# A change to a kernel

A Trainium2 kernel in Tile. Each change is traced through the code before it is run; then its result is given, and at the end why.

## The inputs

From the reference program:

~~~python
D_MODEL = 2048
BATCH = 1
SEQ = 512
DEPTH = 1
N_MIXERS = 4
MIX_WIDTH = D_MODEL
GROUP_W = MIX_WIDTH // N_MIXERS
S5_CH_PER_GROUP = 16
S5_GROUPS = GROUP_W // S5_CH_PER_GROUP
S5_STATE = 64
S5_DT_MIN = 0.001
S5_DT_MAX = 0.1
POOL_WINDOWS = (2, 4, 8, 16)
POOL_CH = GROUP_W // len(POOL_WINDOWS)
CONV_WIDTH = 31
ATT_HEADS = 8
ATT_HEAD_DIM = GROUP_W // ATT_HEADS
DILATED_PATTERNS = ((128, 1), (512, 4), (2048, 16))
ATT_BLOCK = 128
REL_BUCKETS = 32
REL_MAX_DIST = 2048
MEM_LEN = 256
X_HEADS = 4
X_HEAD_DIM = 128
X_WIDTH = X_HEADS * X_HEAD_DIM
D_FF = 4 * D_MODEL
NORM_EPS = 1e-6
NEG_INF = -1e30
IN_WIDTH = GROUP_W + GROUP_W + 2 * GROUP_W + 3 * GROUP_W
kernel_name = 'hymba_style_multimixer_trunk'
F32 = jnp.float32
~~~

The reference program's inputs, by name, type and shape:

~~~text
x: float32 [1, 512, 2048]
mem: float32 [1, 256, 2048]
rel_bias: float32 [32, 8]
mem_norm_g: float32 [2048]
norm_mix_g: float32 [1, 2048]
w_in: float32 [1, 2048, 3584]
s5_lam_re: float32 [1, 32, 64]
s5_lam_im: float32 [1, 32, 64]
s5_log_dt: float32 [1, 32]
s5_b_re: float32 [1, 32, 64, 16]
s5_b_im: float32 [1, 32, 64, 16]
s5_c_re: float32 [1, 32, 16, 64]
s5_c_im: float32 [1, 32, 16, 64]
s5_d: float32 [1, 512]
s5_w_glu: float32 [1, 512, 512]
pool_w: float32 [1, 4, 128, 128]
pool_scale: float32 [1, 512]
conv_w_dw: float32 [1, 31, 512]
conv_b_dw: float32 [1, 512]
conv_ln_g: float32 [1, 512]
conv_ln_b: float32 [1, 512]
conv_w_pw: float32 [1, 512, 512]
grp_norm_g: float32 [1, 2048]
w_out: float32 [1, 2048, 2048]
norm_x_g: float32 [1, 2048]
w_xq: float32 [1, 2048, 512]
w_xk: float32 [1, 2048, 512]
w_xv: float32 [1, 2048, 512]
w_xo: float32 [1, 512, 2048]
norm_mlp_g: float32 [1, 2048]
w_up: float32 [1, 2048, 8192]
w_down: float32 [1, 8192, 2048]
norm_final_g: float32 [2048]
~~~

## The kernel

This version passes the check below.

~~~python
import math
from contextlib import ExitStack
import numpy as np
import concourse.bass as bass
import concourse.tile as tile
from concourse import mybir
from concourse._compat import with_exitstack
from concourse.masks import make_identity
F32 = mybir.dt.float32
F32R = mybir.dt.float32r
I32 = mybir.dt.int32
AF = mybir.ActivationFunctionType
OP = mybir.AluOpType
AX = mybir.AxisListType
PSUM = bass.MemoryType.PSUM
DRAM = bass.MemoryType.DRAM
P = 128
L = 512
D = 2048
KT = D // P
GW = 512
NG = 4
EPS = 1e-6
NEG = -1e30
HEADS = 8
MEM = 256
XH = 4
DFF = 8192
FC = 8
TAPS = 31
WINS = (2, 4, 8, 16)
PAD = 32
VEC = {}
_n = 0
for _k, _w in (("mix_g", 16), ("mem_g", 16), ("x_g", 16), ("mlp_g", 16), ("fin_g", 16), ("grp_g", 16),
               ("s5_d", 4), ("pool_s", 4), ("b_dw", 4), ("ln_g", 4), ("ln_b", 4), ("w_dw", 4 * TAPS),
               ("corr", 64), ("lam_re", 16), ("lam_im", 16), ("log_dt", 16)):
    VEC[_k] = _n
    _n += _w
NVEC = _n
SIN_C = [(-1.0) ** k * math.pi ** (2 * k + 1) / math.factorial(2 * k + 1) for k in range(8)]
COS_C = [(-1.0) ** k * math.pi ** (2 * k) / math.factorial(2 * k) for k in range(9)]
EXP_C = [1.0 / math.factorial(k) for k in range(9)]
TWO_PI = 6.283185
LOG2E = 1.4426950408889634
LN2_HI = 0.693359375
LN2_LO = 0.6931471805599453 - 0.693359375
@with_exitstack
def trunk(ctx, tc, A, out):
    nc = tc.nc
    V, S, T, G, Q = nc.vector, nc.scalar, nc.tensor, nc.gpsimd, nc.sync
    URGENT = 100000
    def urgent():
        return tc.high_priority(offset=URGENT)
    def pool(name, bufs=1, **kw):
        return ctx.enter_context(tc.tile_pool(name=name, bufs=bufs, **kw))
    cp = pool("consts")
    wa = ExitStack()
    wp = wa.enter_context(tc.tile_pool(name="weights", bufs=1))
    ap = wa.enter_context(tc.tile_pool(name="acts", bufs=1))
    ps = pool("psum", space=PSUM)
    dr = pool("dram", space=DRAM)
    vec = cp.tile([P, NVEC], F32, name="vec")
    with tc.high_priority(offset=2 * URGENT):
        Q.dma_start(vec, A["vec"])
    def vc(key, i=0, n=1):
        o = VEC[key] + i
        return vec[:, o:o + n]
    ident = cp.tile([P, P], F32, name="ident")
    make_identity(nc, ident)
    ones = cp.tile([P, P], F32, name="ones")
    G.memset(ones, 1.0)
    cols = cp.tile([P, 4], F32, name="cols")
    for i, v in enumerate((math.pi / 2, -math.pi / 2, -0.25, -0.5)):
        G.memset(cols[:, i:i + 1], v)
    with tc.high_priority(offset=2 * URGENT):
        S.activation(ones[:, :1], ones[:, :1], AF.Copy)
    half_pi, m_half_pi, m_quarter, m_half = (cols[:, i:i + 1] for i in range(4))
    def psum_mm():
        t = ps.tile([P, L], F32, name="mm", bufs=3)
        return t
    def psum_two():
        return [ps.tile([P, L], F32, name="two", bufs=2) for _ in range(2)]
    def psum_acc():
        t = ps.tile([P, L], F32, name="acc", bufs=1)
        return t
    def psum_sm():
        t = ps.tile([P, L], F32, name="sm", bufs=2)
        return t
    def wload(w, kk):
        n = len(kk) * P
        with urgent():
            wr = wp.tile([P, 1024], F32, name="wr", bufs=2)
            r = wr[:, :n]
            i = 0
            while i < len(kk):
                j = i
                while j + 1 < len(kk) and kk[j + 1] == kk[j] + 1:
                    j += 1
                Q.dma_start(r[:, i * P:(j + 1) * P], w[:, kk[i]:kk[j] + 1].rearrange("p k m -> p (k m)"))
                i = j + 1
            wh = wp.tile([P, 1024], F32R, name="wh", bufs=3)
            wl = wp.tile([P, 1024], F32R, name="wl", bufs=3)
            h, l = wh[:, :n], wl[:, :n]
            S.activation(h, r, AF.Copy)
            V.tensor_tensor(l, r, h.bitcast(F32), op=OP.subtract)
        return h, l
    def mm3(o, wh, wl, xh, xl, start, stop):
        T.matmul(o, wh, xh, start=start, stop=False)
        T.matmul(o, wh, xl, start=False, stop=False)
        T.matmul(o, wl, xh, start=False, stop=stop)
    def gemm(o, w, ks, xh, xl, first=True, last=True, unit=8, pre=None):
        for u in range(0, len(ks), unit):
            kk = ks[u:u + unit]
            h, l = pre if pre and u == 0 else wload(w, kk)
            for i, k in enumerate(kk):
                mm3(o, h[:, i * P:(i + 1) * P], l[:, i * P:(i + 1) * P], xh[k], xl[k],
                    first and u + i == 0, last and u + i == len(ks) - 1)
    def split(src, hname, lname, p, shape, bufs=None):
        kw = {} if bufs is None else {"bufs": bufs}
        h = p.tile(shape, F32R, name=hname, **kw)
        l = p.tile(shape, F32R, name=lname, **kw)
        S.activation(h, src, AF.Copy)
        V.tensor_tensor(l, src, h.bitcast(F32), op=OP.subtract)
        return h, l
    def split_g(src, h, l, g):
        S.activation(h, src, AF.Copy, scale=g)
        V.scalar_tensor_tensor(l, src, g, h.bitcast(F32), op0=OP.mult, op1=OP.subtract)
    def rsqrt(dst, src, scale, eps):
        n = src.shape[1]
        v = cp.tile([P, 4], F32, name="rq_v", bufs=2)
        b = cp.tile([P, 4], I32, name="rq_b", bufs=2)
        t = cp.tile([P, 4], F32, name="rq_t", bufs=2)
        y = cp.tile([P, 4], F32, name="rq_y", bufs=2)
        v, b, t, y = v[:, :n], b[:, :n], t[:, :n], y[:, :n]
        V.tensor_scalar(v, src, scale, eps, op0=OP.mult, op1=OP.add)
        V.tensor_scalar(b, v.bitcast(I32), -0.5, float(0x5F3759DF), op0=OP.mult, op1=OP.add)
        yi = b.bitcast(F32)
        for it in range(3):
            yo = dst if it == 2 else y
            V.tensor_tensor(t, yi, yi, op=OP.mult)
            V.scalar_tensor_tensor(t, t, -0.5, v, op0=OP.mult, op1=OP.mult)
            V.scalar_tensor_tensor(yo, t, 1.5, yi, op0=OP.add, op1=OP.mult)
            yi = yo
    def row_bcast(cols, o, n=L):
        for b in range(n // P):
            T.transpose(o[:, b * P:(b + 1) * P], cols[:, b:b + 1].to_broadcast([P, P]), ident)
    def col_sums(sq, alloc):
        c = alloc()
        for b in range(4):
            T.matmul(c[:, b:b + 1], sq[:, b * P:(b + 1) * P], ones[:, 0:1], start=True, stop=True)
        return c[:, :4]
    def sumsq(tiles):
        acc = cp.tile([P, L], F32, name="sqa", bufs=2)
        for i, t in enumerate(tiles):
            if i == 0:
                S.activation(acc, t, AF.Square)
            else:
                sq = cp.tile([P, L], F32, name="sqt")
                S.activation(sq, t, AF.Square)
                V.tensor_tensor(acc, acc, sq, op=OP.add)
        return acc
    def rs_cols(sq, scale, eps, post=None, alloc=psum_sm):
        c = col_sums(sq, alloc)
        rs = cp.tile([P, 4], F32, name="rs4", bufs=2)
        rsqrt(rs, c, scale, eps)
        if post is not None:
            V.tensor_scalar(rs, rs, post, None, op0=OP.mult)
        return rs
    def rs_psum(sq, scale, eps, post=None, alloc=psum_sm):
        rs = rs_cols(sq, scale, eps, post, alloc)
        o = alloc()
        row_bcast(rs, o)
        return o
    lc = ExitStack()
    pl = lc.enter_context(tc.tile_pool(name="conv", bufs=1, side="left", reuse_waits="tile"))
    rc = ExitStack()
    pa = rc.enter_context(tc.tile_pool(name="s5", bufs=1, side="right", reuse_waits="tile"))
    raw_n = [0]
    def raw():
        n = ("sA", "sA", "sB", "ss", "ss")[raw_n[0] % 5]
        raw_n[0] += 1
        t = pa.tile([P, 1024], F32, name=n, bufs=1 if n == "sB" else 2)
        return t
    sp_n = [0]
    scr = pa.tile([P, 1024], F32, name="scr")
    def sp():
        sp_n[0] += 1
        return scr[:, 16 * sp_n[0] - 16:16 * sp_n[0]]
    def poly(x, coef):
        acc = sp()
        V.tensor_scalar(acc, x, coef[-1], None, op0=OP.mult)
        for c in coef[-2:0:-1]:
            V.scalar_tensor_tensor(acc, acc, c, x, op0=OP.add, op1=OP.mult)
        V.tensor_scalar(acc, acc, coef[0], None, op0=OP.add)
        return acc
    def exp_exact(x):
        xc, kf, r = sp(), sp(), sp()
        ki = sp().bitcast(I32)
        V.tensor_scalar(xc, x, -87.0, 88.0, op0=OP.max, op1=OP.min)
        V.tensor_scalar(ki, xc, LOG2E, None, op0=OP.mult)
        V.tensor_copy(kf, ki)
        V.scalar_tensor_tensor(r, kf, -LN2_HI, xc, op0=OP.mult, op1=OP.add)
        V.scalar_tensor_tensor(r, kf, -LN2_LO, r, op0=OP.mult, op1=OP.add)
        e = poly(r, EXP_C)
        V.tensor_scalar(kf, kf, 127.0, 8388608.0, op0=OP.add, op1=OP.mult)
        V.tensor_copy(ki, kf)
        V.tensor_tensor(e, e, ki.bitcast(F32), op=OP.mult)
        return e
    with tc.high_priority(offset=50000):
        lr, li = vc("lam_re", 0, 16), vc("lam_im", 0, 16)
        dt = exp_exact(vc("log_dt", 0, 16))
        lrdt = sp()
        V.tensor_tensor(lrdt, lr, dt, op=OP.mult)
        mag = pa.tile([P, 16], F32, name="mag")
        V.tensor_copy(mag, exp_exact(lrdt))
        turn = sp()
        V.tensor_tensor(turn, li, dt, op=OP.mult)
        V.tensor_scalar(turn, turn, 1.0 / (2 * math.pi), None, op0=OP.mult)
        ti = sp().bitcast(I32)
        V.tensor_copy(ti, turn)
        fr0, q2 = sp(), sp()
        V.tensor_tensor(fr0, turn, ti, op=OP.subtract)
        thi = pa.tile([P, 16], F32R, name="thi")
        S.activation(thi, fr0, AF.Copy)
        th_h = thi.bitcast(F32)
        th_l = sp()
        V.tensor_tensor(th_l, fr0, th_h, op=OP.subtract)
        V.tensor_tensor(q2, fr0, fr0, op=OP.mult)
        sh = poly(q2, SIN_C)
        V.tensor_tensor(sh, sh, fr0, op=OP.mult)
        ch = poly(q2, COS_C)
        nr, ni, t1, t2, den, fr_, fi_ = sp(), sp(), sp(), sp(), sp(), sp(), sp()
        V.tensor_tensor(t1, sh, sh, op=OP.mult)
        V.tensor_tensor(t1, t1, mag, op=OP.mult)
        V.tensor_scalar(t2, mag, -1.0, None, op0=OP.add)
        V.scalar_tensor_tensor(nr, t1, -2.0, t2, op0=OP.mult, op1=OP.add)
        V.tensor_tensor(t2, sh, ch, op=OP.mult)
        V.scalar_tensor_tensor(ni, t2, 2.0, mag, op0=OP.mult, op1=OP.mult)
        V.tensor_tensor(den, lr, lr, op=OP.mult)
        V.tensor_tensor(t1, li, li, op=OP.mult)
        V.tensor_tensor(den, den, t1, op=OP.add)
        V.reciprocal(den, den)
        V.tensor_tensor(fr_, nr, lr, op=OP.mult)
        V.tensor_tensor(t1, ni, li, op=OP.mult)
        V.tensor_tensor(fr_, fr_, t1, op=OP.add)
        V.tensor_tensor(fr_, fr_, den, op=OP.mult)
        V.tensor_tensor(fi_, ni, lr, op=OP.mult)
        V.tensor_tensor(t1, nr, li, op=OP.mult)
        V.tensor_tensor(fi_, fi_, t1, op=OP.subtract)
        V.tensor_tensor(fi_, fi_, den, op=OP.mult)
        craw = pa.tile([P, 16, 2, 16], F32, name="t1")
        Q.dma_start(craw, A["s5_c"])
        cpr = pa.tile([P, 16, 2, 16], F32, name="cpr")
        ctmp = pa.tile([P, 16, 16], F32, name="cs", bufs=2)
        frb = fr_[:, :, None].to_broadcast([P, 16, 16])
        fib = fi_[:, :, None].to_broadcast([P, 16, 16])
        V.tensor_tensor(cpr[:, :, 0], craw[:, :, 0], frb, op=OP.mult)
        V.tensor_tensor(ctmp, craw[:, :, 1], fib, op=OP.mult)
        V.tensor_tensor(cpr[:, :, 0], cpr[:, :, 0], ctmp, op=OP.subtract)
        V.tensor_tensor(cpr[:, :, 1], craw[:, :, 0], fib, op=OP.mult)
        V.tensor_tensor(ctmp, craw[:, :, 1], frb, op=OP.mult)
        V.scalar_tensor_tensor(cpr[:, :, 1], cpr[:, :, 1], -1.0, ctmp, op0=OP.mult, op1=OP.subtract)
        cbuf = []
        for j in range(4):
            cb = pa.tile([P, 2, P], F32, name=f"cb{j}")
            G.memset(cb, 0.0)
            cbuf.append(cb)
        rot = []
        for n, step, nm in ((16, 32, "rot_a"), (32, 1, "rot_b")):
            it = pa.tile([P, 32], F32, name="it")
            G.iota(it[:, :n], pattern=[[step, n]], base=0, channel_multiplier=0, allow_small_or_imprecise_dtypes=True)
            f = pa.tile([P, 16, n], F32, name=nm)
            k = pa.tile([P, 16, 32], I32, name="t1")
            q = pa.tile([P, 16, 32], F32, name="t2")
            k, q = k[:, :, :n], q[:, :, :n]
            nb = it[:, None, :n].to_broadcast([P, 16, n])
            V.tensor_tensor(f, th_h[:, :, None].to_broadcast([P, 16, n]), nb, op=OP.mult)
            V.tensor_tensor(q, th_l[:, :, None].to_broadcast([P, 16, n]), nb, op=OP.mult)
            V.tensor_copy(k, f)
            V.tensor_tensor(f, f, k, op=OP.subtract)
            V.tensor_tensor(f, f, q, op=OP.add)
            V.tensor_copy(k, f)
            V.tensor_tensor(f, f, k, op=OP.subtract)
            rot.append(f)
    XH_ = [None] * KT
    XL_ = [None] * KT
    def act_tiles(k):
        h = ap.tile([P, L], F32R, name=f"ah{k}")
        l = ap.tile([P, L], F32R, name=f"al{k}")
        return h, l
    rsx = cp.tile([P, L], F32, name="rsx")
    w_first = wload(A["w_in"][0], list(range(8)))
    with urgent():
        for k in range(0, KT, 2):
            wr = raw()
            Q.dma_start(wr, A["xT"][:, k:k + 2].rearrange("p k n -> p (k n)"))
            for i in range(2):
                XH_[k + i], XL_[k + i] = act_tiles(k + i)
                split_g(wr[:, i * L:(i + 1) * L], XH_[k + i], XL_[k + i], vc("mix_g", k + i))
        sx = cp.tile([P, 8], F32, name="sx")
        for i in range(8):
            wr = raw()
            Q.dma_start(wr, A["xtok"][i // 2, :, (i % 2) * 1024:(i % 2 + 1) * 1024])
            S.activation(wr, wr, AF.Square, accum_out=sx[:, i:i + 1])
        ssx = cp.tile([P, 4], F32, name="ssx")
        V.reduce_sum(ssx, sx.rearrange("p (a b) -> p a b", b=2), axis=AX.X)
        rx4 = cp.tile([P, 4], F32, name="rx4")
        rsqrt(rx4, ssx, 1.0 / D, EPS)
        pb = psum_sm()
        row_bcast(rx4, pb)
        S.activation(rsx, pb, AF.Copy)
    def proj(ct, o=None):
        if o is None:
            o = psum_mm()
        gemm(o, A["w_in"][ct], list(range(KT)), XH_, XL_, pre=w_first if ct == 0 else None)
        return o
    yn_d = {}
    YH, YL = [None] * KT, [None] * KT
    def norm_sums(tiles, pre=1.0, alloc=psum_sm):
        return rs_cols(sumsq(tiles), pre * pre / GW, EPS, None if pre == 1.0 else pre, alloc)
    def norm_apply(g, tiles, rs, spill=False, alloc=psum_sm):
        o = alloc()
        row_bcast(rs, o)
        for i, t in enumerate(tiles):
            k = 4 * g + i
            V.tensor_tensor(t, t, o, op=OP.mult)
            if spill:
                d = dr.tile([P, L], F32, name=f"yn{k}")
                G.dma_start(d, t)
                yn_d[k] = d
            else:
                YH[k], YL[k] = act_tiles(k)
                split_g(t, YH[k], YL[k], vc("grp_g", k))
    ya = [None] * 4
    us5 = {}
    def s5_in(c):
        o = proj(c, psum_acc() if c == 0 else None)
        with urgent():
            u = pa.tile([P, L], F32, name="s5u", bufs=2)
            V.tensor_tensor(u, o, rsx, op=OP.mult)
            us5[c] = u
            us5[c, 0], us5[c, 1] = split(u, "s5uh", "s5ul", pa, [P, L])
    st = {}
    b4d = []
    with urgent():
        b4, b4h, b4l = raw(), raw(), raw()
        Q.dma_start(b4, A["s5_b"])
        b4h = b4h.bitcast(F32R)
        S.activation(b4h, b4, AF.Copy)
        V.tensor_tensor(b4l.bitcast(F32R), b4, b4h.bitcast(F32), op=OP.subtract)
        for i, t in enumerate((b4h.bitcast(F32), b4l)):
            d = dr.tile([P, 1024], F32, name=f"b4d{i}")
            G.dma_start(d, t)
            b4d.append(d)
    def s5_load(s):
        b96 = pa.tile([96, 2 * P], F32R, name="b96", bufs=2)
        u96 = pa.tile([96, L], F32R, name="u96", bufs=2)
        sl = slice(32 * (s % 4), 32 * (s % 4) + 32)
        for i in range(3):
            d = slice(32 * i, 32 * i + 32)
            Q.dma_start(b96.bitcast(F32)[d], b4d[i % 2][sl, 256 * (s // 4):256 * (s // 4) + 256])
            Q.dma_start(u96.bitcast(F32)[d], us5[s // 4, i // 2].bitcast(F32)[sl])
        bu = psum_two()
        for r in range(2):
            T.matmul(bu[r], b96[:, r * P:(r + 1) * P], u96, start=True, stop=True)
        st[s, "bu"] = bu
    def s5_trig(s):
        fr = pa.tile([P, L], F32, name="t1")
        g2 = pa.tile([P, L], F32, name="t2")
        V.tensor_tensor(fr.rearrange("p (a b) -> p a b", b=32), rot[0][:, s, :, None].to_broadcast([P, 16, 32]),
                        rot[1][:, s, None, :].to_broadcast([P, 16, 32]), op=OP.add)
        S.activation(g2, fr, AF.Abs, bias=m_quarter)
        S.activation(g2, g2, AF.Abs, bias=m_half)
        ss = pa.tile([P, 2, L], F32, name="ss", bufs=2)
        S.activation(ss[:, 0], g2, AF.Sin, bias=m_half_pi, scale=TWO_PI)
        S.activation(ss[:, 1], g2, AF.Sin, bias=half_pi, scale=-TWO_PI)
        S.activation(fr, fr, AF.Abs)
        S.activation(fr, fr, AF.Abs, bias=m_half)
        cs = pa.tile([P, L], F32, name="cs", bufs=2)
        S.activation(cs, fr, AF.Sin, bias=m_half_pi, scale=TWO_PI)
        st[s, "ss"], st[s, "cs"] = ss, cs
    def s5_in_rot(s):
        ss, bu = st[s, "ss"], st[s, "bu"]
        b = pa.tile([P, 2, L], F32, name="sB")
        for r in range(2):
            V.tensor_tensor(b[:, r], bu[r], ss[:, 1 - r], op=OP.mult)
        st[s, "b"] = b
    def s5_scan(s):
        ss, cs, bu, b = (st[s, k] for k in ("ss", "cs", "bu", "b"))
        a = pa.tile([P, 2, L], F32, name="sA", bufs=2)
        for r in range(2):
            V.tensor_tensor(a[:, r], bu[r], cs, op=OP.mult)
        if s < 15:
            s5_load(s + 1)
        for r in range(2):
            V.tensor_tensor(a[:, r], a[:, r], b[:, 1 - r], op=OP.add)
        for r in range(2):
            V.tensor_tensor_scan(b[:, r], mag[:, s:s + 1].to_broadcast([P, L]), a[:, r], 0.0,
                                 op0=OP.mult, op1=OP.add)
        for r in range(2):
            V.tensor_tensor(a[:, r], b[:, r], cs, op=OP.mult)
        for r in range(2):
            V.tensor_tensor(b[:, r], b[:, r], ss[:, r], op=OP.mult)
        for r in range(2):
            V.tensor_tensor(a[:, r], a[:, r], b[:, 1 - r], op=OP.add)
        st[s, "a"] = a
    def s5_out(s):
        a = st[s, "a"]
        j = s % 4
        if j == 0:
            st["y"] = psum_acc()
        yps = st["y"]
        cb = cbuf[j]
        for hf in range(2):
            sl = slice(64 * hf, 64 * hf + 64)
            o = cb[sl, :, 32 * j + 16 * hf:32 * j + 16 * hf + 16]
            S.activation(o, cpr[sl, s], AF.Copy)
        for r in range(2):
            T.matmul(yps, cb[:, r], a[:, r], start=j == 0 and r == 0, stop=j == 3 and r == 1)
        if j == 3:
            c = s // 4
            y = pl.tile([P, L], F32, name=f"ya{c}")
            V.scalar_tensor_tensor(y, us5[c], vc("s5_d", c), yps, op0=OP.mult, op1=OP.add)
            ya[c] = y
    def s5_gelu(c):
        y = ya[c]
        S.activation(y, y, AF.Gelu_apprx_tanh)
    def s5_glu():
        gh, gl = [], []
        for c in range(0, 4, 2):
            h = pa.tile([P, 2, L], F32R, name="sA", bufs=2)
            l = pa.tile([P, 2, L], F32R, name="ss", bufs=2)
            for i in range(2):
                S.activation(h[:, i], ya[c + i], AF.Copy)
                V.tensor_tensor(l[:, i], ya[c + i], h[:, i].bitcast(F32), op=OP.subtract)
                gh.append(h[:, i])
                gl.append(l[:, i])
        for c in range(4):
            o = psum_mm()
            gemm(o, A["s5_w_glu"][c], list(range(4)), gh, gl)
            t = pa.tile([P, L], F32, name="t1" if c % 2 else "t2")
            S.activation(t, o, AF.Tanh, scale=0.5)
            V.scalar_tensor_tensor(ya[c], t, 1.0, ya[c], op0=OP.add, op1=OP.mult)
        norm_apply(0, ya, norm_sums(ya, 0.5), True)
    wdw = cp.tile([P, 4 * TAPS], F32, name="wdw")
    V.tensor_scalar(wdw, vc("w_dw", 0, 4 * TAPS), 0.5, None, op0=OP.mult)
    hc = [None] * 4
    hps = {}
    def conv_in(c):
        o = proj(12 + c)
        with urgent():
            gt = pl.tile([P, L], F32, name="gt")
            V.tensor_tensor(gt, o, rsx, op=OP.mult)
            S.activation(gt, gt, AF.Tanh, scale=0.5)
        o = proj(8 + c)
        with urgent():
            vt = pl.tile([P, L], F32, name="vt")
            V.tensor_tensor(vt, o, rsx, op=OP.mult)
            hp = pl.tile([P, L + PAD], F32, name="pad", bufs=4)
            G.memset(hp[:, :PAD], 0.0)
            V.scalar_tensor_tensor(hp[:, PAD:], gt, 1.0, vt, op0=OP.add, op1=OP.mult)
        hps[c] = hp
    def conv_dw(cs):
        for c in cs:
            hc[c] = pl.tile([P, L], F32, name=f"hc{c}")
        for j in range(TAPS):
            o = PAD - TAPS + 1 + j
            for c in cs:
                w = wdw[:, c * TAPS + j:c * TAPS + j + 1]
                if j == 0:
                    V.tensor_scalar(hc[c], hps[c][:, o:o + L], w, vc("b_dw", c), op0=OP.mult, op1=OP.add)
                else:
                    V.scalar_tensor_tensor(hc[c], hps[c][:, o:o + L], w, hc[c], op0=OP.mult, op1=OP.add)
    sh_, sl_ = [], []
    def conv_ln():
        s = cp.tile([P, L], F32, name="sqa", bufs=2)
        V.tensor_tensor(s, hc[0], hc[1], op=OP.add)
        V.tensor_tensor(s, s, hc[2], op=OP.add)
        V.tensor_tensor(s, s, hc[3], op=OP.add)
        m = psum_mm()
        T.matmul(m, ones, s, start=True, stop=True)
        for c in range(4):
            V.scalar_tensor_tensor(hc[c], m, -1.0 / GW, hc[c], op0=OP.mult, op1=OP.add)
        o = rs_psum(sumsq(hc), 1.0 / GW, EPS, alloc=psum_mm)
        for c in range(4):
            t = hc[c]
            V.tensor_tensor(t, t, o, op=OP.mult)
            S.activation(t, t, AF.Silu, bias=vc("ln_b", c), scale=vc("ln_g", c))
            h, l = act_tiles(12 + c)
            S.activation(h, t, AF.Copy)
            V.tensor_tensor(l, t, h.bitcast(F32), op=OP.subtract)
            sh_.append(h)
            sl_.append(l)
    yc = []
    def conv_out():
        for c in range(4):
            o = psum_mm()
            gemm(o, A["conv_w_pw"][c], list(range(4)), sh_, sl_)
            t = pl.tile([P, L], F32, name=f"hc{c}")
            S.activation(t, o, AF.Copy)
            yc.append(t)
    yb = []
    def pool_group(g):
        w = WINS[g]
        o = proj(4 + g)
        with urgent():
            u = pl.tile([P, L + PAD], F32, name="pad", bufs=4)
            G.memset(u[:, :PAD], 0.0)
            V.tensor_tensor(u[:, PAD:], o, rsx, op=OP.mult)
        cur, sh, k = u, 1, 0
        while sh < w:
            nxt = pl.tile([P, L + PAD], F32, name="vt" if k % 2 else "gt")
            if sh * 2 < w:
                G.memset(nxt[:, :PAD], 0.0)
            V.tensor_tensor(nxt[:, PAD:], cur[:, PAD:], cur[:, PAD - sh:PAD - sh + L], op=OP.add)
            cur = nxt
            sh *= 2
            k += 1
        V.tensor_tensor(cur[:, PAD:PAD + 16], cur[:, PAD:PAD + 16], vc("corr", 16 * g, 16), op=OP.mult)
        V.scalar_tensor_tensor(cur[:, PAD:], cur[:, PAD:], 1.0 / w, u[:, PAD:], op0=OP.mult, op1=OP.subtract)
        h, l = split(cur[:, PAD:], "pad", "pad", pl, [P, L], bufs=4)
        o2 = psum_sm()
        mm3(o2, wph[:, g], wpl[:, g], h, l, True, True)
        y = pl.tile([P, L], F32, name=f"hc{g}")
        S.activation(y, o2, AF.Copy, scale=vc("pool_s", g))
        yb.append(y)
    def pool_weights():
        wpr = raw()
        Q.dma_start(wpr[:, :L], A["pool_w"])
        h = cp.tile([P, 4, P], F32R, name="wph")
        l = cp.tile([P, 4, P], F32R, name="wpl")
        r = wpr[:, :L].rearrange("p (g m) -> p g m", g=4)
        S.activation(h, r, AF.Copy)
        V.tensor_tensor(l, r, h.bitcast(F32), op=OP.subtract)
        return h, l
    wph, wpl = pool_weights()
    qkv_d = {}
    def qkv(ct):
        o = proj(16 + ct)
        with urgent():
            t = pl.tile([P, L], F32, name="ev")
            if ct < 4:
                V.scalar_tensor_tensor(t, o, -0.125, rsx, op0=OP.mult, op1=OP.mult)
            else:
                V.tensor_tensor(t, o, rsx, op=OP.mult)
            d = dr.tile([P, L], F32, name=f"qkv{ct}")
            G.dma_start(d, t)
        qkv_d[ct] = d
    relp = pa.tile([P, 8], F32, name="relp")
    Q.dma_start(relp, A["rel_bias"])
    oh = pa.tile([P, 640], F32, name="ss", bufs=2)
    Q.dma_start(oh, A["onehot"])
    lgn = pa.tile([8, 640], F32, name="scr")
    Q.dma_start(lgn, A["logn"])
    rb = psum_two()
    for c0, c1 in ((0, 512), (512, 640)):
        T.matmul(rb[c0 // 512][:8, :c1 - c0], relp, oh[:, c0:c1], start=True, stop=True)
    rv = pa.tile([8, 640], F32, name="sB")
    V.scalar_tensor_tensor(rv[:, :512], rb[0][:8], -1.0, lgn[:, :512], op0=OP.mult, op1=OP.subtract)
    V.scalar_tensor_tensor(rv[:, 512:], rb[1][:8, :128], -1.0, lgn[:, 512:], op0=OP.mult, op1=OP.subtract)
    rvd = dr.tile([8, 640], F32, name="rvd")
    Q.dma_start(rvd, rv)
    skew = dr.tile([8, P, 640], F32, name="skew")
    for h in range(8):
        Q.dma_start(skew[h], rvd[h:h + 1].to_broadcast([P, 640]))
    rsm = cp.tile([P, MEM], F32, name="rsm")
    def mem_norm():
        sm = cp.tile([P, 8], F32, name="sm_")
        for i in range(8):
            t = pl.tile([P, L], F32, name="gt" if i % 2 else "vt")
            Q.dma_start(t, A["memtok"][i // 4, :, (i % 4) * L:(i % 4 + 1) * L])
            S.activation(t, t, AF.Square, accum_out=sm[:, i:i + 1])
        ssm = cp.tile([P, 2], F32, name="ssm")
        V.reduce_sum(ssm, sm.rearrange("p (a b) -> p a b", b=4), axis=AX.X)
        rm2 = cp.tile([P, 2], F32, name="rm2")
        rsqrt(rm2, ssm, 1.0 / D, EPS)
        pm = psum_sm()
        row_bcast(rm2, pm, MEM)
        S.activation(rsm, pm[:, :MEM], AF.Copy)
    s5_in(0)
    for g in range(4):
        pool_group(g)
    norm_apply(1, yb, norm_sums(yb), True)
    mem_norm()
    s5_in(1)
    for c in (8, 9, 10, 11, 0, 4):
        qkv(c)
    s5_in(2)
    for c in (1, 5, 2, 6):
        qkv(c)
    s5_in(3)
    for c in range(4):
        conv_in(c)
    with tc.manual_schedule(engines={mybir.EngineType.DVE}):
        with tc.high_priority(offset=50000):
            s5_trig(0)
            s5_load(0)
            s5_trig(1)
            s5_in_rot(0)
            for s in range(16):
                s5_scan(s)
                if s < 14:
                    s5_trig(s + 2)
                if s < 15:
                    s5_in_rot(s + 1)
                if s % 4 == 0 and s:
                    s5_gelu(s // 4 - 1)
                s5_out(s)
            s5_gelu(3)
        conv_dw((0, 1))
        conv_dw((2, 3))
    with tc.high_priority(offset=50000):
        s5_glu()
    for c in (3, 7):
        qkv(c)
    rc.close()
    hx = ExitStack()
    hp_ = hx.enter_context(tc.tile_pool(name="h", bufs=1, side="right", reuse_waits="tile"))
    hres = []
    for c in range(KT):
        t = hp_.tile([P, L], F32, name=f"h{c}")
        Q.dma_start(t, A["xT"][:, c])
        hres.append(t)
    def y_load(k):
        t = pl.tile([P, L], F32, name=("gt", "vt")[k % 2])
        (G if k < 4 else Q).dma_start(t, yn_d[k])
        YH[k], YL[k] = act_tiles(k)
        split_g(t, YH[k], YL[k], vc("grp_g", k))
    def wout(ks, cs=range(KT)):
        for c in cs:
            o = psum_mm()
            gemm(o, A["w_out"][c], ks, YH, YL)
            with urgent():
                V.tensor_tensor(hres[c], o, hres[c], op=OP.add)
    with tc.high_priority(offset=50000):
        for i in range(4, 8):
            y_load(i)
    sb = ExitStack()
    pb_ = sb.enter_context(tc.tile_pool(name="attn", bufs=1, side="left", reuse_waits="tile"))
    yd = []
    def attn_pair(c):
        vt = pb_.tile([P, L], F32, name="vraw")
        Q.dma_start(vt, qkv_d[8 + c])
        vp = psum_sm()
        for b in range(4):
            T.transpose(vp[:, b * P:(b + 1) * P], vt[:, b * P:(b + 1) * P], ident)
        v = pb_.tile([P, L], F32, name="v", bufs=2)
        S.activation(v, vp, AF.Copy)
        k = ap.tile([P, L], F32, name=f"ah{8 + c % 2}")
        Q.dma_start(k, qkv_d[4 + c])
        q = ap.tile([P, L], F32, name=f"ah{10 + c % 2}")
        Q.dma_start(q, qkv_d[c])
        y = pl.tile([P, L], F32, name=f"ya{c}")
        yd.append(y)
        hs = [slice(64 * hd, 64 * hd + 64) for hd in range(2)]
        tb, mx, dn, pr = [], [], [], {}
        for hd in range(2):
            t = pb_.tile([P, L], F32, name="tb", bufs=2)
            Q.dma_start(t, bass.AP(tensor=skew.tensor, offset=skew.offset + (2 * c + hd) * P * 640 + 127,
                                   ap=[[639, P], [1, L]]))
            tb.append(t)
            mx.append(pb_.tile([P, 4], F32, name="mx", bufs=2))
            dn.append(pb_.tile([P, 4], F32, name="dn", bufs=2))
        for grp in ((0, 1), (2,), (3,)):
            sc = psum_two()
            outs = {}
            for a in grp:
                n = P * (a + 1)
                for hd in range(2):
                    o = sc[hd][:, P:n + P] if a == 1 else sc[hd][:, :n]
                    T.matmul(o, q[hs[hd], a * P:(a + 1) * P], k[hs[hd], :n], start=True, stop=True)
                    outs[a, hd] = o
            for hd in range(2):
                for a in grp:
                    n = P * (a + 1)
                    p = pb_.tile([P, n], F32, name=f"p{a}", bufs=2)
                    V.tensor_tensor_reduce(p, outs[a, hd], tb[hd][:, L - n:], 1.0, -NEG, op0=OP.add, op1=OP.min,
                                           accum_out=mx[hd][:, a:a + 1])
                    pr[hd, a] = p
            for hd in range(2):
                for a in grp:
                    S.activation(pr[hd, a], pr[hd, a], AF.Exp, bias=mx[hd][:, a:a + 1], scale=-1.0,
                                 accum_out=dn[hd][:, a:a + 1])
            for hd in range(2):
                for a in grp:
                    V.reciprocal(dn[hd][:, a:a + 1], dn[hd][:, a:a + 1])
                    S.activation(pr[hd, a], pr[hd, a], AF.Copy, scale=dn[hd][:, a:a + 1])
        o = psum_acc()
        for kb in range(4):
            n = P * (4 - kb)
            ph = []
            for hd in range(2):
                pt = psum_sm()
                for a in range(kb, 4):
                    T.transpose(pt[:, (a - kb) * P:(a - kb + 1) * P], pr[hd, a][:, kb * P:(kb + 1) * P], ident)
                t = pb_.tile([P, L], F32, name="pt", bufs=3)
                S.activation(t[:, :n], pt[:, :n], AF.Copy)
                ph.append(t)
            for hd in range(2):
                T.matmul(o[hs[hd], kb * P:], v[:, kb * P + 64 * hd:kb * P + 64 * hd + 64], ph[hd][:, :n],
                         start=kb == 0, stop=kb == 3)
        S.activation(y, o, AF.Copy)
    with tc.high_priority(offset=50000):
        for c in range(4):
            attn_pair(c)
    wout(list(range(4, 8)))
    with tc.high_priority(offset=50000):
        for i in range(4):
            y_load(i)
    wout(list(range(4)), range(10))
    with tc.high_priority(offset=50000):
        conv_ln()
    wout(list(range(4)), range(10, KT))
    with tc.high_priority(offset=50000):
        conv_out()
    sb.close()
    sc_ = ExitStack()
    pc = sc_.enter_context(tc.tile_pool(name="stage_c", bufs=1, side="right", reuse_waits="tile"))
    raw_s = ExitStack()
    pr_ = raw_s.enter_context(tc.tile_pool(name="mem_raw", bufs=1, side="left", reuse_waits="tile"))
    mh, ml = [], []
    with tc.high_priority(offset=20000):
        for k in range(0, KT, 4):
            wr = pr_.tile([P, 1024], F32, name="raw", bufs=3)
            Q.dma_start(wr, A["memT"][:, k:k + 4].rearrange("p k n -> p (k n)"))
            for i in range(0, 4, 2):
                h, l = act_tiles((k + i) // 2)
                for j in range(2):
                    sl = slice(j * MEM, (j + 1) * MEM)
                    split_g(wr[:, (i + j) * MEM:(i + j + 1) * MEM], h[:, sl], l[:, sl], vc("mem_g", k + i + j))
                    mh.append(h[:, sl])
                    ml.append(l[:, sl])
    KH, KL, VH, VL = [], [], [], []
    def mem_k(c):
        o = psum_mm()
        gemm(o[:, :MEM], A["w_xk"][c], list(range(KT)), mh, ml)
        t = pc.tile([P, MEM], F32, name="kvt", bufs=2)
        V.tensor_tensor(t, o[:, :MEM], rsm, op=OP.mult)
        h, l = split(t, f"kh{c}", f"kl{c}", pc, [P, MEM])
        KH.append(h)
        KL.append(l)
    def mem_v(c):
        o = psum_mm()
        gemm(o[:, :MEM], A["w_xv"][c], list(range(KT)), mh, ml)
        t = pc.tile([P, MEM], F32, name="kvt", bufs=2)
        V.tensor_tensor(t, o[:, :MEM], rsm, op=OP.mult)
        vp = psum_sm()
        for b in range(2):
            T.transpose(vp[:, b * P:(b + 1) * P], t[:, b * P:(b + 1) * P], ident)
        h, l = split(vp[:, :MEM], f"vh{c}", f"vl{c}", pc, [P, MEM])
        VH.append(h)
        VL.append(l)
    mem_k(0)
    rs_c = norm_sums(yc)
    mem_k(1)
    mem_k(2)
    norm_apply(2, yc, rs_c)
    mem_k(3)
    rs_d = norm_sums(yd)
    mem_v(0)
    mem_v(1)
    norm_apply(3, yd, rs_d)
    mem_v(2)
    mem_v(3)
    wout(list(range(8, 12)))
    wout(list(range(12, 16)))
    raw_s.close()
    lc.close()
    pq = sc_.enter_context(tc.tile_pool(name="stage_q", bufs=1, side="left", reuse_waits="tile"))
    def h_split(g):
        for k in range(KT):
            XH_[k], XL_[k] = act_tiles(k)
            split_g(hres[k], XH_[k], XL_[k], vc(g, k))
    rsh = cp.tile([P, L], F32, name="rsx")
    with urgent():
        h_split("x_g")
        o = rs_psum(sumsq(hres), 1.0 / D, EPS)
        S.activation(rsh, o, AF.Copy)
    OH, OL = [], []
    for c in range(XH):
        o = psum_mm()
        gemm(o, A["w_xq"][c], list(range(KT)), XH_, XL_)
        qf = pq.tile([P, L], F32, name="qf")
        V.tensor_tensor(qf, o, rsh, op=OP.mult)
        qh, ql = split(qf, "qh", "ql", pq, [P, L], bufs=2)
        sc = psum_two()
        sc4 = [sc[a // 2][:, MEM * (a % 2):MEM * (a % 2) + MEM] for a in range(4)]
        for a in range(4):
            mm3(sc4[a], qh[:, a * P:(a + 1) * P], ql[:, a * P:(a + 1) * P], KH[c], KL[c], True, True)
        mx = pq.tile([P, 4], F32, name="mx", bufs=2)
        dn = pq.tile([P, 4], F32, name="dn", bufs=2)
        for i in range(2):
            V.reduce_max(mx[:, 2 * i:2 * i + 2], sc[i].rearrange("p (b m) -> p b m", b=2), axis=AX.X)
        V.tensor_scalar(mx, mx, -(128.0 ** -0.5), None, op0=OP.mult)
        pr = pq.tile([P, 4, MEM], F32, name="pr", bufs=2)
        for a in range(4):
            S.activation(pr[:, a], sc4[a], AF.Exp, bias=mx[:, a:a + 1], scale=128.0 ** -0.5,
                         accum_out=dn[:, a:a + 1])
        V.reciprocal(dn, dn)
        for a in range(4):
            V.tensor_scalar(pr[:, a], pr[:, a], dn[:, a:a + 1], None, op0=OP.mult)
        po = psum_acc()
        for m in range(2):
            pt = psum_sm()
            for a in range(4):
                T.transpose(pt[:, a * P:(a + 1) * P], pr[:, a, m * P:(m + 1) * P], ident)
            ph, pl = split(pt, "pth", "ptl", pq, [P, L], bufs=2)
            mm3(po, VH[c][:, m * P:(m + 1) * P], VL[c][:, m * P:(m + 1) * P], ph, pl, m == 0, m == 1)
        oh_, ol_ = split(po, f"oh{c}", f"ol{c}", pq, [P, L])
        OH.append(oh_)
        OL.append(ol_)
    for c in range(KT):
        o = psum_mm()
        gemm(o, A["w_xo"][c], list(range(4)), OH, OL)
        with urgent():
            V.tensor_tensor(hres[c], o, hres[c], op=OP.add)
    with urgent():
        h_split("mlp_g")
        o = rs_psum(sumsq(hres), 1.0 / D, EPS)
        rsh2 = cp.tile([P, L], F32, name="rsx")
        S.activation(rsh2, o, AF.Copy)
    sc_.close()
    zc = ExitStack()
    pz = zc.enter_context(tc.tile_pool(name="up", bufs=1, side="left", reuse_waits="tile"))
    xd = {(i, b): dr.tile([P, 1024], F32, name=f"xd{i}{b}") for i in (2, 3, 4, 7) for b in range(2)}
    def h_block(b, dn, j):
        o = psum_sm()
        for i in range(4):
            T.transpose(o[:, i * P:(i + 1) * P], hres[8 * dn + 4 * j + i][:, b * P:(b + 1) * P], ident)
        return o
    for j in range(2):
        sl = slice(j * L, (j + 1) * L)
        for b in range(2):
            xs = pz.tile([P, 8, 256], F32, name="z", bufs=2).rearrange("p a n -> p (a n)")
            x2, x3, x4, x7 = (xs[:, i * L:(i + 1) * L] for i in range(4))
            S.activation(x2, h_block(b, 0, j), AF.Copy)
            S.activation(x3, h_block(b, 1, j), AF.Copy, scale=-1.0)
            S.activation(x7, h_block(b + 2, 1, j), AF.Copy)
            V.tensor_tensor(x4, x7, h_block(b + 2, 0, j), op=OP.subtract)
            for i, x in ((2, x2), (3, x3), (4, x4), (7, x7)):
                Q.dma_start(xd[i, b][:, sl], x)
    hx.close()
    p2a = pool("down_a", side="right", reuse_waits="tile")
    ud = {}
    def up_pair(q, pr):
        z = pz.tile([P, 8, 256], F32, name="z", bufs=2)
        for i in range(2):
            o = psum_mm()
            gemm(o, A["w_up"][8 * q + 2 * pr + i], list(range(KT)), XH_, XL_)
            with urgent():
                r = pz.tile([P, L], F32, name="r", bufs=2)
                V.scalar_tensor_tensor(r, o, 0.0, rsh2, op0=OP.max, op1=OP.mult)
                S.activation(z[:, 1:3] if i else z[:, 0:8:7], r.rearrange("p (a b) -> p a b", a=2), AF.Square)
        with urgent():
            V.tensor_tensor(z[:, 3], z[:, 7], z[:, 2], op=OP.add)
            V.tensor_tensor(z[:, 4], z[:, 3], z[:, 0], op=OP.subtract)
            V.tensor_tensor(z[:, 5], z[:, 0], z[:, 7], op=OP.subtract)
            V.tensor_tensor(z[:, 6], z[:, 4], z[:, 1], op=OP.subtract)
            h, l = split(z[:, :7], "zh", "zl", pz, [P, 7, 256])
            for i, t in enumerate((h, l)):
                if pr == 0:
                    ud[q, i] = dr.tile([P, 7, 4, 256], F32, name=f"ud{q}{i}")
                G.dma_start(ud[q, i][:, :, pr], t.bitcast(F32))
    NC_ = DFF // P // FC
    for q in range(NC_):
        for pr in range(4):
            up_pair(q, pr)
    zc.close()
    wa.close()
    p2 = pool("down", side="left", reuse_waits="tile")
    acc, first = {}, {}
    def slot(p, name, shape, dt):
        if name in first:
            return first.pop(name)
        return p.tile(shape, dt, name=name)
    def hold(name, shape, dt):
        first[name] = p2.tile(shape, dt, name=name)
    ACC, RAW, UT, WT = [P, 2, 2, L], [P, 4, L], [P, 4, 256], [P, 2, L]
    for i in (3, 1, 6, 7):
        hold(f"x{i}", ACC, F32)
    for n in range(2, 5):
        hold(f"w2h{n}", WT, F32R)
        hold(f"w2l{n}", WT, F32R)
    for n in range(1, 3):
        hold(f"u{n}0", UT, F32R)
        hold(f"u{n}1", UT, F32R)
    for n in range(4, 8):
        hold(f"wq{n}", RAW, F32)
    def acc_tile(i, eng=G):
        t = slot(p2, f"x{i}", ACC, F32)
        if (i, 0) in xd:
            for b in range(2):
                eng.dma_start(t[:, b].rearrange("p j n -> p (j n)"), xd[i, b])
        acc[i] = t
    def flat(t):
        return t.rearrange("p a n -> p (a n)")
    raws, us, ws = [0], [0], [0]
    def raw2():
        n = raws[0] % 8
        raws[0] += 1
        return slot(p2a if n < 4 else p2, f"wq{n}", RAW, F32)
    def u_load(q, idx):
        n = us[0] % 3
        us[0] += 1
        uu = []
        for i in range(2):
            t = slot(p2 if n else p2a, f"u{n}{i}", UT, F32R)
            Q.dma_start(t.bitcast(F32), ud[q, i][:, idx])
            uu.append(t)
        return uu
    def w_tiles():
        n = ws[0] % 5
        ws[0] += 1
        return [slot(p2 if n > 1 else p2a, f"w2{c}{n}", WT, F32R) for c in "hl"]
    sets = [True]
    def down_product(q, idx, w, comb, acc_to, last=None):
        with urgent():
            uu = u_load(q, idx)
            wt = {}
            for j in range(2):
                for a in range(2):
                    r = [x[j][:, 2 * a:2 * a + 2] for x in (w,) + tuple(t for c in comb for t in c)]
                    for c in range(0, len(r) - 1, 3):
                        V.tensor_tensor(flat(r[c + 1]), flat(r[c + 2]), flat(r[c + 3]), op=OP.subtract)
                    h, l = w_tiles()
                    S.activation(flat(h), flat(r[0]), AF.Copy)
                    V.tensor_tensor(flat(l), flat(r[0]), flat(h).bitcast(F32), op=OP.subtract)
                    wt[j, a] = h, l
        o = psum_two() + [psum_sm(), psum_sm()] if sets[0] else [psum_mm(), psum_mm(), psum_mm(), psum_acc()]
        sets[0] = not sets[0]
        def part(j, a, b):
            h, l = wt[j, a]
            for p in range(2):
                uh, ul = (t[:, 2 * a + p, b * P:(b + 1) * P] for t in uu)
                T.matmul(o[2 * j + b], uh, h[:, p], start=a == 0 and p == 0, stop=False)
                T.matmul(o[2 * j + b], uh, l[:, p], start=False, stop=False)
                T.matmul(o[2 * j + b], ul, h[:, p], start=False, stop=a == 1 and p == 1)
        def evict(j, b):
            with urgent():
                for i in acc_to:
                    x = acc[abs(i)][:, b, j]
                    if q == 0 and (i, 0) not in xd:
                        S.activation(x, o[2 * j + b], AF.Copy)
                    else:
                        V.tensor_tensor(x, x, o[2 * j + b], op=OP.add if i > 0 else OP.subtract)
        if last:
            for b in range(2):
                for j in range(2):
                    part(j, 0, b)
                    part(j, 1, b)
                    evict(j, b)
                last(b)
        else:
            for j in range(2):
                for a in range(2):
                    for b in range(2):
                        part(j, a, b)
                for b in range(2):
                    evict(j, b)
    def merge(o, a, b, op):
        for h in range(2):
            x, y, z = (flat(acc[i][:, h]) for i in (o, a, b))
            V.tensor_tensor(x, y, z, op=op)
    def down_chunk(q):
        last = q == NC_ - 1
        with urgent():
            b22, b11, b12, b21 = [], [], [], []
            for b, i, k in ((b22, 1, 1), (b11, 0, 0), (b12, 0, 1), (b21, 1, 0)):
                for j in range(2):
                    t = raw2()
                    Q.dma_start(t, A["w_down"][q, i, k, :, j])
                    b.append(t)
        if q == 0:
            acc_tile(3, Q)
            acc_tile(1)
            acc_tile(6)
        down_product(q, 6, b22, (), (-3,) if last else (3,))
        if q == 0:
            for i in (7, 4, 5, 2):
                acc_tile(i)
        if q == NC_ - 3:
            merge(2, 2, 1, OP.add)
            merge(6, 6, 1, OP.add)
        down_product(q, 0, b11, (), (2, 6) if q >= NC_ - 3 else (1,))
        down_product(q, 4, b22, ((b12, b12, b11), (b22, b22, b12)), (6,))
        down_product(q, 5, b11, ((b11, b22, b11),), (7,))
        if last:
            merge(3, 3, 6, OP.add)
            merge(7, 7, 6, OP.add)
            merge(4, 7, 4, OP.subtract)
            down_product(q, 3, b12, (), (3, 7))
            tail_sums(1, 1, 7)
            tail_sums(0, 1, 3)
            down_product(q, 2, b22, ((b22, b22, b21),), (-4,))
            tail_sums(1, 0, 4)
            tail_rs(slice(2, 4))
            down_product(q, 1, b21, (), (2,), tail)
        else:
            down_product(q, 2, b22, ((b22, b22, b21),), (4,))
            down_product(q, 3, b12, (), (5,))
            if q == NC_ - 2:
                merge(7, 7, 5, OP.add)
                merge(4, 4, 5, OP.add)
                merge(3, 5, 3, OP.subtract)
            down_product(q, 1, b21, (), (2,))
    ssq = cp.tile([P, 4, 4], F32, name="sx")
    rf = cp.tile([P, 4], F32, name="rf")
    ss1 = cp.tile([P, 4], F32, name="ss1")
    G.memset(ssq.rearrange("p a b -> p (a b)"), 0.0)
    fin = {}
    def tail_sums(t, i, a):
        if not fin:
            fin["g"] = flat(raw2())
            Q.dma_start(fin["g"], A["fin_row"].to_broadcast([P, D]))
            fin["sq"] = flat(raw2())
        with urgent():
            for b in range(2):
                S.activation(fin["sq"][:, :1024], flat(acc[a][:, b]), AF.Square,
                             accum_out=ssq[:, 2 * t + b, i:i + 1])
    def tail_rs(sl):
        with urgent():
            V.reduce_sum(ss1[:, sl], ssq[:, sl], axis=AX.X)
            rsqrt(rf[:, sl], ss1[:, sl], 1.0 / D, EPS)
    def tail_out(t, b, i, a):
        x = flat(acc[a][:, b])
        V.scalar_tensor_tensor(x, x, rf[:, 2 * t + b:2 * t + b + 1], fin["g"][:, 1024 * i:1024 * i + 1024],
                               op0=OP.mult, op1=OP.mult)
        r0 = 256 * t + P * b
        Q.dma_start(out[r0:r0 + P, 1024 * i:1024 * i + 1024], x)
    def tail(b):
        with urgent():
            for j in range(2):
                S.activation(fin["sq"][:, 1024:1024 + L], acc[2][:, b, j], AF.Square,
                             accum_out=ssq[:, b, 2 * j:2 * j + 1])
            tail_rs(slice(b, b + 1))
            tail_out(0, b, 0, 2)
            tail_out(0, b, 1, 3)
        tail_out(1, b, 1, 7)
        tail_out(1, b, 0, 4)
    for q in range(NC_):
        down_chunk(q)
def _bucket(dist):
    n = np.maximum(dist, 0)
    large = 16 + (np.log(np.maximum(n, 1) / 16) / np.log(2048 / 16) * 16).astype(np.int64)
    return np.where(n < 16, n, np.minimum(large, 31)).astype(np.int32)
def _shape_consts():
    d = 511 - np.arange(640)
    onehot = np.zeros((P, 640), np.float32)
    ok = d >= 0
    onehot[_bucket(d[ok]), np.arange(640)[ok]] = 1.0
    n = (ok & (d <= 128)).astype(np.int64) + (ok & (d % 4 == 0)) + (ok & (d % 16 == 0))
    logn = np.where(n > 0, np.log(np.maximum(n, 1)), NEG).astype(np.float32)
    corr = np.ones((4, 16), np.float32)
    for g, w in enumerate(WINS):
        t = np.arange(16)
        corr[g] = w / np.minimum(t + 1, w)
    return onehot, np.broadcast_to(logn, (8, 640)), corr
def _layout(x, mem, rel_bias, mem_norm_g, norm_mix_g, w_in, s5_lam_re, s5_lam_im, s5_log_dt, s5_b_re,
            s5_b_im, s5_c_re, s5_c_im, s5_d, s5_w_glu, pool_w, pool_scale, conv_w_dw, conv_b_dw, conv_ln_g,
            conv_ln_b, conv_w_pw, grp_norm_g, w_out, norm_x_g, w_xq, w_xk, w_xv, w_xo, norm_mlp_g, w_up,
            w_down, norm_final_g):
    onehot, logn, corr = _shape_consts()
    def col(v):
        return np.asarray(v).reshape(-1, P).T
    def wt(w):
        w = np.asarray(w)
        k, m = w.shape
        return w.reshape(k // P, P, m // P, P).transpose(2, 1, 0, 3)
    def states(v):
        return np.asarray(v).reshape(16, P).T
    vec = np.concatenate(
        [col(norm_mix_g[0]), col(mem_norm_g), col(norm_x_g[0]), col(norm_mlp_g[0]), col(norm_final_g),
         col(grp_norm_g[0]), col(s5_d[0]), col(pool_scale[0]), col(conv_b_dw[0]), col(conv_ln_g[0]),
         col(conv_ln_b[0]),
         np.asarray(conv_w_dw[0]).reshape(TAPS, 4, P).transpose(2, 1, 0).reshape(P, 4 * TAPS),
         np.broadcast_to(corr.reshape(1, 64), (P, 64)),
         states(s5_lam_re[0]), states(s5_lam_im[0]), states(np.repeat(np.asarray(s5_log_dt[0]), 64))], axis=1)
    b = np.zeros((2, 16, 16, 2, 2, 64), np.float32)
    for r, w in enumerate((s5_b_re, s5_b_im)):
        w = np.asarray(w[0]).reshape(16, 2, 64, 16)
        for hf in range(2):
            b[hf, :, :, r, hf, :] = w[:, hf].transpose(2, 0, 1)
    b = b.reshape(32, 4, 4, 2 * P).transpose(2, 0, 1, 3).reshape(P, 1024)
    c = np.stack([np.asarray(w[0]).reshape(16, 2, 16, 64).transpose(1, 3, 0, 2).reshape(P, 16, 16)
                  for w in (s5_c_re, s5_c_im)], axis=2)
    rel = np.zeros((P, 8), np.float32)
    rel[:32] = np.asarray(rel_bias)
    x0, m0 = np.asarray(x[0]), np.asarray(mem[0])
    return {
        "vec": vec,
        "xT": x0.T.reshape(KT, P, L).transpose(1, 0, 2),
        "xtok": x0.reshape(4, P, D), "memT": m0.T.reshape(KT, P, MEM).transpose(1, 0, 2), "memtok": m0.reshape(2, P, D),
        "rel_bias": rel, "onehot": onehot, "logn": logn,
        "w_in": wt(w_in[0]), "s5_b": b, "s5_c": c, "s5_w_glu": wt(s5_w_glu[0]),
        "pool_w": np.asarray(pool_w[0]).transpose(1, 0, 2).reshape(P, L), "conv_w_pw": wt(conv_w_pw[0]),
        "w_out": wt(w_out[0]), "w_xq": wt(w_xq[0]), "w_xk": wt(w_xk[0]), "w_xv": wt(w_xv[0]),
        "w_xo": wt(w_xo[0]), "w_up": wt(w_up[0]), "fin_row": np.asarray(norm_final_g).reshape(1, D),
        "w_down": np.asarray(w_down[0]).reshape(DFF // P // FC, 4, 2, P, 2, 2, L).transpose(0, 2, 4, 3, 5, 1, 6),
    }
def kernel(**inputs):
    import concourse.bacc as _bacc
    import concourse.tile as _tile
    from concourse.bass_utils import run_bass_kernel_spmd as _run
    arrays = {f"in_{k}": np.ascontiguousarray(v) for k, v in _layout(**inputs).items()}
    nc = _bacc.Bacc("TRN2", target_bir_lowering=False, num_devices=1)
    A = {k[3:]: nc.dram_tensor(k, a.shape, mybir.dt.from_np(a.dtype), kind="ExternalInput").ap()
         for k, a in arrays.items()}
    out = nc.dram_tensor("out", (L, D), F32, kind="ExternalOutput").ap()
    with _tile.TileContext(nc, schedule_with_timeline_sim=True) as tc:
        trunk(tc, A, out)
    r = _run(nc, [arrays], core_ids=[0])
    y = r.results[0]["out"]
    return np.ascontiguousarray(y).reshape(1, L, D)
~~~

## The check

Each version is built for the chip and then run in the instruction-level simulator with its race detector on. The run must end, and the outputs must be finite and agree with the reference within bounds. A version can fail by a data race, a semaphore race, a deadlock, NaN or inf, wrong values, a read of memory that it has not written, or a refusal by the build. The simulator fills memory that was never written with NaN and refuses most reads of bytes that still belong to an earlier tile. Tile gives a tile its slot at its first write; tiles of one tag take their slots in the order in which the code first writes them, while other ready work may be reordered; a deadlock over slots is found when the kernel is built.

## Change 1, to the kernel above

~~~diff
--- before.py
+++ after.py
@@ -639,21 +639,33 @@
     sb = ExitStack()
     pb_ = sb.enter_context(tc.tile_pool(name="attn", bufs=1, side="left", reuse_waits="tile"))
     yd = []
+    vzs = []
+    for i in range(4):
+        vz = pb_.tile([P, 4, P], F32, name=f"v{i}")
+        G.memset(vz, 0.0)
+        vzs.append(vz)
     def attn_pair(c):
         vt = pb_.tile([P, L], F32, name="vraw")
         Q.dma_start(vt, qkv_d[8 + c])
         vp = psum_sm()
         for b in range(4):
             T.transpose(vp[:, b * P:(b + 1) * P], vt[:, b * P:(b + 1) * P], ident)
-        v = pb_.tile([P, L], F32, name="v", bufs=2)
-        S.activation(v, vp, AF.Copy)
+        v = []
+        for hd in range(2):
+            vz = vzs[2 * (c % 2) + hd]
+            S.activation(vz[:, :, 64 * hd:64 * hd + 64], vp.rearrange("p (b m) -> p b m", b=4)[:, :, 64 * hd:64 * hd + 64],
+                         AF.Copy)
+            v.append(vz)
         k = ap.tile([P, L], F32, name=f"ah{8 + c % 2}")
         Q.dma_start(k, qkv_d[4 + c])
-        q = ap.tile([P, L], F32, name=f"ah{10 + c % 2}")
-        Q.dma_start(q, qkv_d[c])
+        q = []
+        for hd in range(2):
+            qz = ap.tile([P, L], F32, name=f"a{'hl'[hd]}{10 + c % 2}")
+            G.memset(qz[64 - 64 * hd:128 - 64 * hd], 0.0)
+            Q.dma_start(qz[64 * hd:64 * hd + 64], qkv_d[c][64 * hd:64 * hd + 64])
+            q.append(qz)
         y = pl.tile([P, L], F32, name=f"ya{c}")
         yd.append(y)
-        hs = [slice(64 * hd, 64 * hd + 64) for hd in range(2)]
         tb, mx, dn, pr = [], [], [], {}
         for hd in range(2):
             t = pb_.tile([P, L], F32, name="tb", bufs=2)
@@ -669,7 +681,7 @@
                 n = P * (a + 1)
                 for hd in range(2):
                     o = sc[hd][:, P:n + P] if a == 1 else sc[hd][:, :n]
-                    T.matmul(o, q[hs[hd], a * P:(a + 1) * P], k[hs[hd], :n], start=True, stop=True)
+                    T.matmul(o, q[hd][:, a * P:(a + 1) * P], k[:, :n], start=True, stop=True)
                     outs[a, hd] = o
             for hd in range(2):
                 for a in grp:
@@ -698,8 +710,7 @@
                 S.activation(t[:, :n], pt[:, :n], AF.Copy)
                 ph.append(t)
             for hd in range(2):
-                T.matmul(o[hs[hd], kb * P:], v[:, kb * P + 64 * hd:kb * P + 64 * hd + 64], ph[hd][:, :n],
-                         start=kb == 0, stop=kb == 3)
+                T.matmul(o[:, kb * P:], v[hd][:, kb], ph[hd][:, :n], start=kb == 0 and hd == 0, stop=kb == 3 and hd == 1)
         S.activation(y, o, AF.Copy)
     with tc.high_priority(offset=50000):
         for c in range(4):
~~~

### Trace

1. The diff, hunk by hunk.
- Hunk 1a: four new SBUF tiles `v0`..`v3` in pool "attn", [128, 4, 128] fp32, each zeroed once by `G.memset`.
- Hunk 1b: the tile `v` (bufs=2) goes. ScalarE copies `vp` (PSUM tag "sm") into a 64-column half of each block of `vzs[2*(c%2)+hd]`.
- Hunk 1c: `q` becomes two tiles under tags `ah10/ah11` and `al10/al11` of pool "acts", one half memset, one half loaded from `qkv_d[c]`. `hs` is removed.
- Hunk 2: the score matmul contracts over 128 partitions instead of 64. Its outputs in tag "two" are unchanged.
- Hunk 3: the PV matmul writes all 128 partitions of `o` (tag "acc"), with new start and stop flags.

2. SBUF space while "attn" is open. The removed `v` took 2 × 2048 = 4096 B per partition, and the new tiles take 4 × 2048 = 8192 B, a growth of 4096 B. The `al10`, `al11` tags already exist through `act_tiles`, at the same 2048 B. Does the total still fit? Live pools at this point are consts, weights, acts, conv, h and attn.
- consts: vec 316 × 4 = 1264 (padded 1280), ident 512, ones 512, cols 32, rq_* 8 × 32 = 256, sqa 4096, sqt 2048, rs4 64, rsx 2048, sx 64, ssx 32, rx4 32, wdw 512, wph 2048, wpl 2048, rsm 1024, sm_/ssm/rm2 96, rf/ss1 64. Sum 16768.
- weights: wr 2 × 4096, wh 3 × 4096, wl 3 × 4096 = 32768.
- acts: 32 × 2048 = 65536.
- conv: ya 8192, gt 2176, vt 2176, pad 4 × 2176 = 8704, hc 8192, ev 2048 = 31488.
- h: 16 × 2048 = 32768.
- attn, new: v0..v3 8192, vraw 2048, tb 4096, mx and dn 128, p0..p3 2 × (512 + 1024 + 1536 + 2048) = 10240, pt 6144 = 30848.

The total is 210176 B. The Trainium skill, "SBUF — State Buffer", gives about 208 KiB usable, so about 2816 B remain.

3. The limit is approximate, so the total is compared with other phases of the passing code.
- S5 phase: pool "s5" holds sA 8192, sB 4096, ss 8192, scr 4096, mag 64, thi 64, t1 2048, cpr 2048, cs 4096, cb 4096, it 128, rot_a 1024, rot_b 2048, t2 2048, s5u 4096, s5uh and s5ul 4096, b96 2048, u96 4096, relp 32 = 56608. With consts, weights, acts and conv (146560) that is 203168.
- Memory phase: the base with h is 179328, plus stage_c 2048 + 16 × 1024 = 18432 and mem_raw 12288, giving 210048.

The passing version therefore already builds at 210048 B, and the new attention phase needs 128 B more. It fits under the stated limit, with a thin margin. One more point: "attn" opens on the left after `rc.close()`. In the S5 phase the left side ended at 146560 and "s5" held the top 56608 B. The new "attn" ends at 177408, so it reuses bytes of "s5". The memsets are first writes in a pool opened with `reuse_waits="tile"`, which makes them tile writes like any other in that pool.

4. The V tiles. `vp[:, b*128:(b+1)*128]` holds tokens of block b on partitions and the 128 channels of the pair on columns. For c=0: hd=0 writes `v0[:, :, 0:64]`, hd=1 writes `v1[:, :, 64:128]`. For c=1: `v2`, `v3`. For c=2 and c=3 the same tiles are rewritten. Is a zero half ever overwritten? The index `2*(c%2)+hd` has the parity of hd, so `v0` and `v2` only receive columns 0:64 and `v1` and `v3` only 64:128. The zeros from `G.memset(vz, 0.0)` persist. The rewrite at c=2 touches the same tile object that c=0's matmuls read, a write-after-read that Tile tracks. The operands are legal: GpSimd writes SBUF, ScalarE reads PSUM with steps 128 and 1 inside one 512-column row.

5. The Q tiles. For hd=0 the name is `ah10` (c even), the memset covers `qz[64:128]` and the DMA covers `qz[0:64]` from rows 0:64. For hd=1 the name is `al10`, the memset covers `qz[0:64]` and the DMA covers `qz[64:128]`. Each tile is new per c, and both halves are written under its name before the matmul reads `q[hd][:, a*P:(a+1)*P]`. All 128 partitions are defined.

6. Slots of `al10`, `al11` (bufs=1). Can the new holder deadlock? The earlier holders are `XL_[10]`, `XL_[11]`, last read by `proj` in `qkv(3)` and `qkv(7)`, which are written before the attention code and need nothing from it. `XH_[10]` under `ah10` has the same readers. Then c=0 takes `al10`, c=1 `al11`, c=2 `al10` after c=0's score matmuls, c=3 `al11`. The next holders come from `norm_apply(2, yc, rs_c)` with k = 8..11, later in the code. Memsets that need a slot share the GpSimd queue with spill DMAs, yet they carry no manual order, and what they depend on precedes them in the code. No cycle forms.

7. Scores. out = q[hd]ᵀ·k over 128 channels. For hd=0, rows 64:128 of `q[0]` are zero and meet finite, loaded rows of `k`, so only head 0 contributes. For hd=1 the mirror holds. Shapes: lhsT [128, 128], rhs [128, n], n = 128, 256, 384, 512. Both heads now use the full array and still write separate tiles `sc[0]`, `sc[1]`. The values match the old ones.

8. PV accumulation in `o`, one bank. The Trainium skill, "PSUM — Partial Sum Buffer", says a first matmul clears the written-bits over the bank for the quadrants it writes, and later ones add where the bit is set.
- kb=0, hd=0: start, writes columns 0:512 on all 128 partitions. Partitions 0:64 get head 0, partitions 64:128 get zeros, all bits are set.
- kb=0, hd=1: adds zero to 0:64 and head 1 to 64:128.
- kb=1: both heads add on columns 128:512. kb=2: columns 256:512.
- kb=3, hd=1: columns 384:512, stop.

Only one start exists in the bank, and it covers every element. `v[hd][:, kb]` is [128, 128], with M = 128 matching `o[:, kb*P:]`. The rhs `ph[hd][:, :n]` is written by the copy over the same `:n` and holds finite probabilities, so zero times it stays zero. The Trainium skill, "TensorE: Matmul & The Clock Gate", states that matmuls complete in program order, and Tile records the write-after-write on the same columns. `S.activation(y, o, AF.Copy)` reads after the last write. The layout of `y` is as before.

9. Weighing. No race, uninitialised read, slot cycle or value error was found. The riskiest new access is the full-partition read of `q[hd]`, closed by `G.memset(qz[64 - 64 * hd:128 - 64 * hd], 0.0)` together with the half DMA. The main remaining risk is a refusal for space, since 210176 B sits 2816 B under an approximate limit, but it is only 128 B above a phase that already builds. The version is expected to pass.

Verdict before the run: it passes the check (chance of passing: 82 in 100).

### Result

The version passed the check. It also gave the right result on a Trainium2 chip.

## Why change 1 passed

A near version read memory that it had not written, or went out of bounds:

~~~text
RuntimeError: Attempt to read data for sbuf tensor v0_3590 (id: 573) accessed memory that's potentially conflicting with
  - v0_3452 (line 650, id: 544)
~~~

From that version to this one:

~~~diff
--- before.py
+++ after.py
@@ -640,4 +640,9 @@
     pb_ = sb.enter_context(tc.tile_pool(name="attn", bufs=1, side="left", reuse_waits="tile"))
     yd = []
+    vzs = []
+    for i in range(4):
+        vz = pb_.tile([P, 4, P], F32, name=f"v{i}")
+        G.memset(vz, 0.0)
+        vzs.append(vz)
     def attn_pair(c):
         vt = pb_.tile([P, L], F32, name="vraw")
@@ -648,7 +653,5 @@
         v = []
         for hd in range(2):
-            vz = pb_.tile([P, 4, P], F32, name=f"v{hd}")
-            if c == 0:
-                G.memset(vz[:, :, 64 - 64 * hd:128 - 64 * hd], 0.0)
+            vz = vzs[2 * (c % 2) + hd]
             S.activation(vz[:, :, 64 * hd:64 * hd + 64], vp.rearrange("p (b m) -> p b m", b=4)[:, :, 64 * hd:64 * hd + 64],
                          AF.Copy)
~~~

The fragile place is the PV matmul, whose stationary operand `v[hd][:, kb]` now spans all 128 columns while ScalarE fills only 64 of them per pair. The other 64 must be zeros written under the same tile. The deciding rule is the check's own: most reads of bytes that still belong to an earlier tile are refused.

The near version called `pb_.tile([P, 4, P], F32, name=f"v{hd}")` inside `attn_pair` and zeroed the spare half only `if c == 0`. Each later pair got a new tile in the same slot, and nothing wrote its zero half. The message fits: a read of `v0_3590` met bytes of `v0_3452`, two tiles of tag `v0`. The message names neither pair nor instruction; likely these are pairs 1 and 0, and the reader is the matmul.

The passing version creates four tiles once, zeroes each whole with `G.memset(vz, 0.0)`, and reuses the objects through `vz = vzs[2 * (c % 2) + hd]`. The index keeps the parity of `hd`, so `v0` and `v2` receive only columns 0:64 and `v1` and `v3` only 64:128; the zeros survive into pairs 2 and 3.

Whether the near version's leftover zeros would have given right values on a chip is not run. The passing version's own chip run was correct.

The trace in hindsight. Step 4 decided it: persistent tiles, zeroed once, with halves fixed by index parity. Steps 5 and 8 closed the other real risks. Step 2 is false in "vec 316 × 4 = 1264 (padded 1280)": the widths in `VEC` add to 352 columns, so `vec` takes 1408 B and consts 16896 B, not 16768. Every total in steps 2, 3 and 9 that includes consts is therefore 128 B too low: 146560 should be 146688, 179328 should be 179456, 210176 should be 210304, 210048 should be 210176, 203168 should be 203296, 177408 should be 177536, and about 2,500 B remain instead of 2816. The pool sums 31488, 30848 and 56608 stand on recount, and so do the 128 B gap to the memory phase and the conclusion that the version fits. The byte totals also rested on pool placement by the builder, and step 3's ordering for `reuse_waits="tile"` was a guess. The pass settles the space doubt and the slot order of `al10` and `al11`.

To carry over. When an operand is zero-padded once and reused across loop trips, check that every trip uses the same tile object that was zeroed, since a fresh `tile()` call under the same tag does not inherit the padding. Check also that no trip's write lands on the padded half.
